# A change to a kernel

A Trainium2 kernel in raw Bass. Each change is traced through the code before it is run; then its result is given, and at the end why.

## The inputs

From the reference program:

~~~python
D_MODEL = 1024
BATCH = 1
SEQ = 1024
DEPTH = 1
DEC_BATCH = 8
DEC_SEQ = 1
PAST_LEN = 8192
PAGE_SIZE = 128
N_META = 16
MIX_WIDTH = D_MODEL
CONV_WIDTH = MIX_WIDTH // 2
CONV_K = 3
RWKV_WIDTH = MIX_WIDTH - CONV_WIDTH
RWKV_HEAD = 64
RWKV_HEADS = RWKV_WIDTH // RWKV_HEAD
W_LORA = 32
A_LORA = 32
G_LORA = 96
RW_COLS = 3 * RWKV_WIDTH + W_LORA + A_LORA + G_LORA
IN_COLS = 3 * CONV_WIDTH + RW_COLS
PEER_HEADS = 8
N_KEYS = 128
N_EXPERTS = N_KEYS * N_KEYS
PEER_TOPK = 16
QUERY_DIM = 256
HALF = QUERY_DIM // 2
PEER_BLOCK = 128
LN_EPS = 1e-5
GN_EPS = RWKV_HEAD * 1e-5
ALPHA = (2 * DEPTH) ** 0.25
BETA = (8 * DEPTH) ** -0.25
kernel_name = 'hymba_conv_rwkv7_peer_step'
_drawn_inputs = setup_inputs
def setup_inputs(seed: int = 0) -> dict:
    key = jax.random.key(seed)
    ks = jax.random.split(key, 32)
    f32 = jnp.float32
    nrm = lambda k, shape, s: jax.random.normal(k, shape, f32) * s
    L = DEPTH
    return {
        'x_prompt': nrm(ks[0], (BATCH, SEQ, D_MODEL), 1.0),
        'x_sample': nrm(ks[1], (DEC_BATCH, DEC_SEQ, D_MODEL), 1.0),
        'state_conv': nrm(ks[2], (L, DEC_BATCH, CONV_K - 1, CONV_WIDTH), 0.5),
        'state_shift': nrm(ks[3], (L, DEC_BATCH, D_MODEL), 1.0),
        'state_wkv': nrm(ks[4], (L, DEC_BATCH, RWKV_HEADS, RWKV_HEAD, RWKV_HEAD), 0.3),
        'meta_tokens': nrm(ks[5], (N_META, D_MODEL), 1.0),
        'ln_in_g': 1.0 + nrm(ks[6], (D_MODEL,), 0.02),
        'ln_in_b': nrm(ks[7], (D_MODEL,), 0.02),
        'w_in': nrm(ks[8], (L, D_MODEL, IN_COLS), D_MODEL ** -0.5),
        'conv_w': nrm(ks[9], (L, CONV_K, CONV_WIDTH), CONV_K ** -0.5),
        'mu': jax.random.uniform(ks[10], (L, RW_COLS), f32),
        'w0': jax.random.uniform(ks[11], (L, RWKV_WIDTH), f32, -3.0, 2.0),
        'w_up': nrm(ks[12], (L, W_LORA, RWKV_WIDTH), 0.5 * W_LORA ** -0.5),
        'a0': nrm(ks[13], (L, RWKV_WIDTH), 0.5),
        'a_up': nrm(ks[14], (L, A_LORA, RWKV_WIDTH), A_LORA ** -0.5),
        'g_up': nrm(ks[15], (L, G_LORA, RWKV_WIDTH), G_LORA ** -0.5),
        'k_k': 0.85 + nrm(ks[16], (L, RWKV_WIDTH), 0.05),
        'k_a': 1.0 + nrm(ks[17], (L, RWKV_WIDTH), 0.05),
        'r_k': nrm(ks[18], (L, RWKV_HEADS, RWKV_HEAD), 0.1),
        'gn_g': 1.0 + nrm(ks[19], (L, RWKV_WIDTH), 0.02),
        'gn_b': nrm(ks[20], (L, RWKV_WIDTH), 0.02),
        'w_o': nrm(ks[21], (L, MIX_WIDTH, D_MODEL), BETA * MIX_WIDTH ** -0.5),
        'ln1_g': 1.0 + nrm(ks[22], (L, D_MODEL), 0.02),
        'ln1_b': nrm(ks[23], (L, D_MODEL), 0.02),
        'w_q': nrm(ks[24], (L, D_MODEL, PEER_HEADS * QUERY_DIM), D_MODEL ** -0.5),
        'sub_keys': nrm(ks[25], (L, PEER_HEADS, 2, N_KEYS, HALF), HALF ** -0.5),
        'peer_u': nrm(ks[26], (L, N_EXPERTS, D_MODEL), D_MODEL ** -0.5),
        'peer_v': nrm(ks[27], (L, N_EXPERTS, D_MODEL), BETA),
        'ln2_g': 1.0 + nrm(ks[28], (L, D_MODEL), 0.02),
        'ln2_b': nrm(ks[29], (L, D_MODEL), 0.02),
    }
def setup_inputs(seed=0):
    import zlib
    import numpy as np
    out = dict(_drawn_inputs(seed))
    spreads = {}
    factors = {'k_k': 3.203, 'gn_g': 3.309, 'gn_b': 3.445, 'ln2_g': 2.708, 'ln2_b': 2.929}
    for name, (base, spread) in spreads.items():
        noise = np.random.default_rng([zlib.crc32(name.encode()), seed]).standard_normal(out[name].shape)
        drawn = base * np.exp(spread * noise) if base else spread * noise
        out[name] = __import__('jax').numpy.asarray(drawn.astype(out[name].dtype))
    for name, factor in factors.items():
        out[name] = (out[name] * factor).astype(out[name].dtype)
    return out
~~~

## The kernel

This version passes the check below. Parts that the changes do not touch are left out, as marked.

~~~python
from contextlib import ExitStack
import math
import concourse.bass as bass
from concourse import mybir
F32 = mybir.dt.float32
U32 = mybir.dt.uint32
ALU = mybir.AluOpType
ACT = mybir.ActivationFunctionType
AX_X = mybir.AxisListType.X
P = 128
D = 1024
KT = D // P
# ... lines 13 to 16 left out
RW = 512
PAIRS = RW // P
HD = 64
# ... lines 20 to 28 left out
CHUNK = 64
# ... lines 30 to 33 left out
GN_EPS = HD * 1e-5
ALPHA = 2.0 ** 0.25
LOG_DECAY = math.exp(-0.5)
PEER_HEADS = 8
N_KEYS = 128
TOPK = 16
# ... lines 40 to 42 left out
RING = 8
# ... lines 44 to 53 left out
    def step(ins):
        count[0] += 1
        ins.then_inc(sem, 1)
        eng.wait_ge(sem, count[0])
    return step
def input_phase(nc, t, d):
    ctx = ExitStack()
    with ctx:
# ... lines 62 to 70 left out
        turned = ctx.enter_context(nc.psum_tensor("turned", [P, 2, 512], F32))
        keys_ps = ctx.enter_context(nc.psum_tensor("keys_ps", [P, 2, 4, N_KEYS], F32))
        turned2 = ctx.enter_context(nc.psum_tensor("turned2", [P, 2, 512], F32))
        sem = lambda n: ctx.enter_context(nc.semaphore(n))
# ... lines 75 to 82 left out
        rows = [C_PROMPT] + [P] * TBLOCKS
# ... lines 84 to 137 left out
        def _(dve):
# ... lines 139 to 141 left out
            def statistics(i):
# ... lines 143 to 148 left out
                dve.tensor_scalar(rstd[0:n, s, :], moments[0:n, s, 1:2], LN_EPS, None, ALU.add).then_inc(var_ready, 1)
            statistics(0)
            for i in range(TILES):
# ... lines 152 to 159 left out
                dve.tensor_tensor(x, x, ln_gb[0:n, 1, :], ALU.add).then_inc(norm_ready, 1)
        @block.tensor
        def _(pe):
            pe.wait_ge(ident_done, 5)
            for i in range(TILES):
# ... lines 165 to 168 left out
                for half in range(2):
                    if i >= 1:
                        pe.wait_ge(turned_read, 2 * i - 1 + half)
                    buf = (turned, turned2)[half]
                    for k in range(4):
                        kt = half * 4 + k
# ... lines 175 to 188 left out
        def _(act):
            act_chain = ctx.enter_context(nc.semaphore("in_act_chain"))
# ... lines 191 to 195 left out
            for i in range(TILES):
# ... lines 197 to 200 left out
                for half in range(2):
                    buf = (turned, turned2)[half]
                    act.wait_ge(turned_ready, 2 * i + 1 + half)
                    act.activation(t.hT[:, half * 4:half * 4 + 4, c0:c0 + n],
                                   buf[:, 0, :].rearrange("p (k n) -> p k n", k=4)[:, :, 0:n], ACT.Copy).then_inc(turned_read, 1)
            act.wait_ge(turned_ready, 2 * TILES + 1)
            act.activation(t.par[:, :], turned[:, 1, 64:64 + PAR_COLS], ACT.Copy).then_inc(act_chain, 1)
            act.activation(t.conv_state[:, :, :], turned[:, 1, 0:64].rearrange("p (c n) -> p c n", c=4), ACT.Copy).then_inc(act_chain, 1)
            act.wait_ge(act_chain, 2)
            for g in range(HP // 4):
                act.wait_ge(keys_turned, g + 1)
                act.activation(t.keysT[:, 4 * g:4 * g + 4, :], keys_ps[:, g % 2, :, :], ACT.Copy).then_inc(keys_read, 1)
def project_phase(nc, t, d):
    ctx = ExitStack()
    with ctx:
        sb = lambda n, s: ctx.enter_context(nc.sbuf_tensor(n, s, F32))
        sem = lambda n: ctx.enter_context(nc.semaphore(n))
# ... lines 218 to 305 left out
        def _(act):
            done = signals(act)
            done(act.activation(t.samp[:, 5, 0:1, 0], t.ident[:, 0:1], ACT.Copy), act_chain)
            for i, (kind, c, _, m) in enumerate(jobs):
                if i in in_raw:
# ... lines 311 to 315 left out
                    act.sem_inc(job_read[i % 2], 1)
# ... lines 317 to 322 left out
                elif kind == "w":
# ... lines 324 to 327 left out
                    act.sem_inc(job_read[i % 2], 1)
                    act.wait_ge(sig_ready, c + 1)
                    act.activation(t.samp[:, 5, :, c], sig[:, 0:NS], ACT.Exp, scale=-LOG_DECAY).then_inc(act_chain, 1)
                elif kind == "a":
# ... lines 332 to 335 left out
                    act.sem_inc(job_read[i % 2], 1)
# ... lines 337 to 347 left out
        def _(dve):
# ... lines 349 to 356 left out
            def shift_mix(i, p, m, mu, out):
                dve.wait_ge(raw_ready, in_raw.index(i) + 1)
# ... lines 359 to 362 left out
            for i, (kind, c, _, m) in enumerate(jobs):
                al, be, ka, rh, vt = (x[:, c % 2, WKV_OFF:] for x in (alpha, beta, kappa, rho, vT))
                p = raw[:, in_raw.index(i) % 2, :] if i in in_raw else None
                if kind == "wa":
                    shift_mix(i, p, m, t.mu_lora[0:m, 0:1], lora_wa[:, :])
                    dve.sem_inc(lora_mixed, 1)
                elif kind == "gd":
                    shift_mix(i, p, m, t.mu_lora[0:m, 1:2], lora_g[0:m, :])
                    dve.sem_inc(lora_mixed, 1)
# ... lines 372 to 391 left out
                elif kind == "norm":
                    dve.wait_ge(raw_ready, in_raw.index(i) + 1)
# ... lines 394 to 408 left out
                elif kind == "v":
# ... lines 410 to 413 left out
                    dve.sem_inc(pair_ready, 1)
class Stages:
    def __init__(self, sem, names):
        self.sem, self.names = sem, names
        self.emitted = 0
    def start(self, eng):
        eng.sem_inc(self.sem, len(self.names))
# ... lines 421 to 424 left out
    def wait(self, eng, turn, *steps):
        steps = [(x, 0) if isinstance(x, str) else x for x in steps]
        eng.wait_ge(self.sem, turn * len(self.names) + max((1 - back) * len(self.names) + self.names.index(name) + 1
                                                         for name, back in steps))
def pick_experts(dve, step, rows, val, idx, k, best, expert):
# ... lines 430 to 432 left out
    flat, flat2 = k.sums[n].rearrange("p a b -> p (a b)"), k.sums2[n].rearrange("p a b -> p (a b)")
# ... lines 434 to 446 left out
def pick_tiles(nc, ctx, name):
    k = Tiles()
    k.sums = ctx.enter_context(nc.sbuf_tensor(name + "_sums", [P, TOPK, TOPK], F32))
    k.sums2 = ctx.enter_context(nc.sbuf_tensor(name + "_sums2", [P, TOPK, TOPK], F32))
    k.place = ctx.enter_context(nc.sbuf_tensor(name + "_place", [P, TOPK], U32))
    k.half = ctx.enter_context(nc.sbuf_tensor(name + "_half", [P, 2, TOPK], U32))
# ... lines 453 to 457 left out
class Stages:
    def __init__(self, sem, names):
        self.sem, self.names = sem, names
        self.emitted = 0
    def start(self, eng):
        eng.sem_inc(self.sem, len(self.names))
    def at(self, name):
        assert self.names[self.emitted % len(self.names)] == name, name
        self.emitted += 1
        return self.sem
    def value(self, turn, *steps):
        steps = [(x, 0) if isinstance(x, str) else x for x in steps]
        return turn * len(self.names) + max((1 - back) * len(self.names) + self.names.index(name) + 1 for name, back in steps)
def steady_phase(nc, t, d):
    ctx = ExitStack()
    with ctx:
        sb = lambda n, s, dt=F32: ctx.enter_context(nc.sbuf_tensor(n, s, dt))
        sem = lambda n: ctx.enter_context(nc.semaphore(n))
        H = PEER_HEADS
        flat = lambda x: x.rearrange("p a b -> p (a b)")
        N_CONSTS = 28
        NW = 4
        k = pick_tiles(nc, ctx, "ep")
        u, v = t.rings[:, 0:RING, :], t.rings[:, RING:2 * RING, :]
        diag = sb("diag", [P, RING, P])
        idx = sb("idx", [P, 4, TOPK], U32)
# ... lines 484 to 490 stand in the diff
        al2, be2, ka2, rh2, vt2 = (ops[:, j] for j in range(5))
        o = sb("wkv_o", [P, PAIRS, P])
        yc, lora = sb("yc_block", [P, PAIRS, P]), sb("lora_block", [G_LORA, P])
        tile = lambda n: sb(n, [P, PAIRS, CHUNK])
        ud, ue, nd, r_, q_ = (tile(n) for n in ("ud", "ue", "nd", "r_", "q_"))
        shared = sb("front_shared", [P, 6, PAIRS, CHUNK])
        g_ka, g_br, g_kr, be_t, ka_t, v_t = (shared[:, i] for i in range(6))
        rk, square, gn_std = (shared[:, 2 * i:2 * i + 2].rearrange("p a c n -> p (a c n)").rearrange("p (c n) -> p c n", c=PAIRS) for i in range(3))
# ... lines 499 to 501 left out
        eye, upper, upper_eq = sb("eye", [P, CHUNK]), sb("upper", [P, CHUNK]), sb("upper_eq", [P, CHUNK])
        upper_in, upper_out, lower_in = sb("upper_in", [P, CHUNK]), sb("upper_out", [P, CHUNK]), sb("lower_in", [P, CHUNK])
# ... lines 504 to 507 left out
        others = sb("others", [P, N_KEYS])
# ... lines 509 to 521 left out
        samp_rows, samp_vecs, samp_sa = diag[0:R, 0:2, :], per_head(diag[0:BH, 2:5, :]), diag[0:BH, 5, 0:HD]
        samp_o, z_rows = sb("samp_o", [BH, 2, HD]), y[0:NS + 2, 0:CONVW]
        PER = P // NS
        EACH = SLOTS // PER
        assert EACH == RING
        samp_top = flat(ops[:, 0]).rearrange("p (j h a k) -> p j h a k", j=2, h=H, a=2)
        samp_val, samp_place = samp_top[:, 0], samp_top[:, 1]
        samp_best, samp_ex, samp_total = (ops[0:NS, 1, i, :].rearrange("p (h k) -> p h k", h=H) for i in range(3))
        samp_total = samp_total[:, :, 0:1]
        samp_expert = sb("samp_expert", [NS, H, TOPK], U32)
        samp_idx, samp_gate, samp_hu = sb("samp_idx", [P, EACH], U32), sb("samp_gate", [P, EACH]), sb("samp_hu", [P, EACH])
        by_token = sb("by_token", [P, NS])
# ... lines 534 to 541 stand in the diff
        consts, const_loaded, ops_loaded, h_loaded = sem("st_consts"), sem("st_const_loaded"), sem("ops_loaded"), sem("h_loaded")
        x_taken, turn_chain, block_chain, start_chain = sem("x_taken"), sem("turn_chain"), sem("block_chain"), sem("start_chain")
        picked, dots, gelu_ready, act_ready, diag_ready, v_used = (
            sem("picked"), sem("dots"), sem("gelu_ready"), sem("act_ready"), sem("diag_ready"), sem("v_used"))
        exp_ready, sum_read, var_ready, std_ready, y_ready, y_stored, y_free = (
            sem("exp_ready"), sem("sum_read"), sem("ep_var"), sem("ep_std"), sem("ep_y"), sem("ep_y_stored"), sem("y_free"))
        waited_pool, waited_dve, waited_pe, waited_sp = (sem(f"waited_{e}") for e in ("pool", "dve", "pe", "sp"))
# ... lines 549 to 562 left out
        HALVES = [["U", "N", "BT", "U2", "N2", "KA", "R1", "U4", "Q1", "N4", "KT", "R2", "U8", "Q2", "N8"],
                  ["VT", "R3", "Q3", "BR", "MT", "M", "KR", "M2", "Z1", "X", "Z", "SA", "S", "O"]]
        PRODUCTS = HALVES[0] + HALVES[1]
        products = Stages(sem("wkv_products"), PRODUCTS)
        copies = Stages(sem("wkv_copies"), ["be_t", "u2", "n2", "u4", "n4", "ka_t", "u8", "n8", "v_t", "mt", "m", "m2", "xx", "sa", "o"])
        vectors = Stages(sem("wkv_vectors"), ["ud", "r", "nd", "q", "ue", "g_ka", "r1", "q1", "r2", "q2", "r3", "q3", "g_br", "g_kr",
                                              "z1", "z", "s_sum", "s"])
        reader = {"U": (vectors, "ue"), "N": (vectors, "nd"), "BT": (copies, "be_t"), "U2": (copies, "u2"), "N2": (copies, "n2"),
# ... lines 571 to 575 left out
        front_pe = Stages(sem("front_pe"), ["mean", "bonus", "gate", "var", "mix", "turned"]
                          + [n for j in range(HP) for n in (f"q{j}", f"s{j}")])
        front_act = Stages(sem("front_act"), ["square", "gn_std", "ln_std", "h1T"] + [f"q{j}" for j in range(HP)])
        front_dve = Stages(sem("front_dve"), ["rk0", "rk", "centred", "bonus", "var", "inv", "scaled", "gain", "offset", "plus", "y",
# ... lines 580 to 589 stand in the diff
            return [j for j in range(HP) if SCORE_SLOTS[j] == (n - 6) * TOPK + s - back]
        def over_turns(eng, a_turn, finish):
            a_turn(0, 0, None, sums=False)
            with eng.Fori(0, TBLOCKS - 1) as b:
# ... lines 594 to 645 left out
        def _(sp):
# ... lines 647 to 664 left out
            def load_wq(nb):
                for j in range(HP):
                    sp.wait_ge(front_pe.sem, front_pe.value(nb, f"q{j - NW}" if j >= NW else (f"q{j + HP - NW}", 1)))
                    sp.sem_inc(waited_sp, 1)
# ... lines 669 to 683 left out
            for j, n in enumerate(("ln1_g", "ln1_b")):
                sp.dma_start(ln1_gb[:, j, :], d[n][0:1, :].broadcast_to([P, D])).then_inc(const_loaded, 16)
            for j, n in enumerate(("ln2_g", "ln2_b")):
                sp.dma_start(ln2_gb[:, j, :], d[n][0:1, :].broadcast_to([P, D])).then_inc(const_loaded, 16)
# ... lines 688 to 699 left out
            for kt in range(KT):
                sp.dma_start(w_o[:, kt, :], d["w_o"][0, kt * P:(kt + 1) * P, :]).then_inc(const_loaded, 16)
            for n in range(8, 3 * PAIRS):
                load_conv_w(n)
            for stored in conv_stored:
                sp.wait_ge(stored, 16 * 3 * PAIRS // 2)
# ... lines 706 to 711 left out
            sp.sem_inc(y_free, 1)
            def after_norm(nb):
                sp.wait_ge(front_dve.sem, front_dve.value(nb, "y"))
                sp.sem_inc(waited_sp, 1)
                sp.wait_ge(front_pe.sem, front_pe.value(nb, "mix"))
                sp.sem_inc(waited_sp, 1)
            def store_y(b):
                sp.wait_ge(y_ready, b + 1)
                sp.sem_inc(waited_sp, 1)
                sp.dma_start(d["y_prompt"][0, bass.ds(b * P, P), :], y[:, :]).then_inc(y_stored, 16)
                sp.wait_ge(y_stored, b * 16 + 16)
                sp.sem_inc(waited_sp, 1)
                sp.sem_inc(y_free, 1)
            after_norm(0)
            load_block(1)
            sp.wait_ge(x_taken, 1)
            load_h(1)
            with sp.Fori(0, TBLOCKS - 2) as b:
# ... lines 730 to 732 left out
                sp.wait_ge(x_taken, b + 2)
                sp.sem_inc(waited_sp, 1)
# ... lines 735 to 740 left out
            sp.wait_ge(x_taken, TBLOCKS)
# ... lines 742 to 747 left out
            sp.wait_ge(front_dve.sem, front_dve.value(TBLOCKS, "h1"))
            sp.dma_start(d["h1_rows"], h[0:NS, :]).then_inc(h1_stored, 16)
            sp.wait_ge(h1_stored, 16)
            for b in range(NS):
                sp.dma_start(x_samp[b * PER:(b + 1) * PER, :], d["h1_rows"][b:b + 1, :].broadcast_to([PER, D])).then_inc(x_samp_loaded, 16)
# ... lines 753 to 762 left out
            sp.wait_ge(state_stored, 16 * PAIRS)
        @block.gpsimd
        def _(pool):
# ... lines 766 to 821 left out
            def a_turn(turn, n, nb, sums=True, dots_left=True, new_block=None):
                last = n == H - 1 and isinstance(turn, int)
                for s in range(TOPK):
                    own = s + RING < TOPK
                    row = (s + RING) % TOPK
                    if dots_left:
# ... lines 828 to 832 left out
                        pool.sem_inc(waited_pool, 1)
                        index = samp_idx[:, row:row + 1] if last and not own else idx[:, (n if own else n + 1) % 4, row:row + 1]
                        gather(pool, u[:, s % RING, :], d["peer_u"][0], index).then_inc(u_landed[s % RING], 16)
                    if sums or not own:
                        pool.wait_ge(v_used, turn * TOPK + s - RING + 1)
                        pool.sem_inc(waited_pool, 1)
                        index = idx[:, (n - 1 if own else n) % 4, row:row + 1] if own or dots_left else samp_idx[:, row:row + 1]
                        gather(pool, v[:, s % RING, :], d["peer_v"][0], index).then_inc(v_landed[s % RING], 16)
            over_turns(pool, a_turn, lambda b: None)
        @block.tensor
        def _(pe):
            def chunk_step(ci, name, dst):
# ... lines 845 to 852 stand in the diff
                        pe.wait_ge(vectors.sem, vectors.value(ci, *V))
                    if A:
                        pe.wait_ge(copies.sem, copies.value(ci, *A))
                    pe.sem_inc(waited_pe, 1)
                    for c in range(PAIRS):
                        for head in range(2):
                            rows = slice(head * HD, (head + 1) * HD)
# ... lines 860 to 862 left out
                    last.then_inc(products.at(name), 1)
# ... lines 864 to 876 left out
            def norm_slot(nb, s, rows):
                if s == 0:
                    if rows == P:
                        pe.wait_ge(copies.sem, copies.value(nb * 2 + 2, "o"))
# ... lines 881 to 889 stand in the diff
                        pe.wait_ge(ops_loaded, 160 + 112)
                        pe.wait_ge(samp_copied, 3)
                    for c in range(PAIRS):
                        last = pe.matmul(bank[2][:, c * P:(c + 1) * P], g_up[:, c * P:(c + 1) * P], lora[:, :], start=True, stop=True)
                    last.then_inc(front_pe.at("gate"), 1)
# ... lines 895 to 903 stand in the diff
                    y_in = yc[:, kt, :] if kt < PAIRS else o[:, kt - PAIRS, :]
                    for half in range(2):
                        last = pe.matmul(wide_ps[0:rows, half, :], y_in[:, 0:rows], w_o[:, kt, half * 512:(half + 1) * 512],
                                         start=(kt == 0), stop=(kt == KT - 1))
                    if kt == KT - 1:
                        last.then_inc(front_pe.at("mix"), 1)
            def turn_h1(nb, rows):
                pe.wait_ge(front_dve.sem, front_dve.value(nb, "h1"))
                pe.sem_inc(waited_pe, 1)
                for kt in range(KT):
                    last = pe.transpose(bank[kt // 4][:, (kt % 4) * P:(kt % 4) * P + rows], h[0:rows, kt * P:(kt + 1) * P],
                                        t.ident[0:rows, 0:rows])
                last.then_inc(front_pe.at("turned"), 1)
            def query(nb, j, rows):
                pe.wait_ge(wq_loaded[j % NW], (nb * (HP // NW) + j // NW + 1) * 16)
                pe.wait_ge(front_act.sem, front_act.value(nb, f"q{j - 2}" if j >= 2 else "h1T"))
                pe.sem_inc(waited_pe, 1)
                for kt in range(KT):
                    last = pe.matmul(bank[2 + j % 2][:, 0:rows], w_q[:, j % NW, kt, :], h1T[:, kt, 0:rows],
                                     start=(kt == 0), stop=(kt == KT - 1))
# ... lines 924 to 931 stand in the diff
            def front_slot(nb, n, s):
                rows, n = rows_and_stage(nb, n)
                if n <= 4 and rows == P:
                    if n == 1 and s == 0:
                        if not (isinstance(nb, int) and nb == 0):
                            pe.wait_ge(ops_loaded, nb * 112 + 160 + 112)
                        pe.wait_ge(front_dve.sem, front_dve.value(nb, (f"top{HP - 1}", 1)))
                        pe.sem_inc(waited_pe, 1)
# ... lines 940 to 944 left out
                elif (n, s) == (1, 0):
                    pe.wait_ge(front_dve.sem, front_dve.value(nb, (f"top{HP - 1}", 1)))
# ... lines 947 to 967 left out
            def a_turn(turn, n, nb, sums=True, dots_left=True, new_block=None):
                head = (n - 1) % H
                for s in range(TOPK):
                    if sums:
                        if n == 1 and s == 0:
                            pe.wait_ge(sum_read, nb)
                        pe.wait_ge(v_landed[s % RING], (turn * 2 + s // RING - 1) * 16)
# ... lines 975 to 983 left out
                if not dots_left:
                    pe.wait_ge(front_dve.sem, front_dve.value(TBLOCKS, f"top{HP - 1}"))
# ... lines 986 to 995 left out
            for half in range(2):
                pe.transpose(bank[half][0:R, 0:P], samp[:, half * R:(half + 1) * R], t.ident[:, :]).then_inc(samp_turned, 1)
            pe.sem_inc(v_used, RING)
            pe.sem_inc(sum_read, 1)
# ... lines 1000 to 1002 left out
            def conv_slot(n):
                for m in range(conv_first(n), conv_first(n + 1)):
                    unit, kt = m // KT, m % KT
# ... lines 1006 to 1031 left out
        def _(act):
            def chunk_step(ci, name, dst):
                copied = {"BT": be_t, "U2": u2, "N2": n2, "U4": u4, "N4": n4, "KT": ka_t, "U8": u8, "N8": n8, "VT": v_t, "MT": mt,
                          "M": m_, "M2": m2, "X": xx, "SA": sa, "O": o[:, :, dst:dst + CHUNK]}
                if name in copied:
                    act.wait_ge(products.sem, products.value(ci, name))
                    act.activation(copied[name][:, :, :], ps(name), ACT.Copy).then_inc(copies.at(reader[name][1]), 1)
            def front_slot(nb, n, s):
# ... lines 1040 to 1042 left out
                elif (n, s) == (1, 0):
                    act.wait_ge(state_turned, 1)
                    act.activation(flat(s_out), bank[0][:, 0:PAIRS * HD], ACT.Copy).then_inc(state_out, 1)
                    act.wait_ge(samp_turned, 4)
                    for hd in range(2):
                        r = slice(hd * HD, (hd + 1) * HD)
                        src = bank[1][r, 0:BH].rearrange("p (b c h) -> p h c b", b=NS, c=PAIRS)[:, hd]
                        act.activation(o[r, :, 0:NS], src, ACT.Copy).then_inc(samp_copied, 1)
                elif (n, s) == (5, 2):
                    act.wait_ge(front_dve.sem, front_dve.value(nb, "centred"))
                    act.activation(flat(square), flat(o), ACT.Square).then_inc(front_act.at("square"), 1)
                elif (n, s) == (5, 4):
                    act.wait_ge(front_dve.sem, front_dve.value(nb, "var"))
                    act.activation(flat(gn_std), flat(gn_std), ACT.Sqrt).then_inc(front_act.at("gn_std"), 1)
                elif (n, s) == (5, 14):
                    act.wait_ge(front_dve.sem, front_dve.value(nb, "ln_var"))
                    act.activation(rs1[0:rows, :], rs1[0:rows, :], ACT.Sqrt).then_inc(front_act.at("ln_std"), 1)
                elif (n, s) == (6, 0):
# ... lines 1061 to 1067 stand in the diff
                        act.wait_ge(front_pe.sem, front_pe.value(nb, f"q{j}"))
                        act.activation(q[:, j % 2, 0:rows], bank[2 + j % 2][:, 0:rows], ACT.Copy).then_inc(front_act.at(f"q{j}"), 1)
                elif (n, s) == (10, 4):
                    act.wait_ge(samp_diff, 1)
# ... lines 1072 to 1075 left out
            def a_turn(turn, n, nb, sums=True, dots_left=True, new_block=None):
                par = n % 2
                last = n == H - 1 and isinstance(turn, int)
                for s in range(TOPK):
                    if sums:
# ... lines 1081 to 1083 left out
                        act.activation(diag[:, s % RING, :], t.ident[:, :], ACT.Copy, scale=act_v[:, 1 - par, s:s + 1]).then_inc(diag_ready, 1)
# ... lines 1085 to 1096 left out
                else:
                    act.wait_ge(act_ready, turn + 1)
                    for e in range(EACH):
                        act.wait_ge(v_used, turn * TOPK + e + 1)
                        act.activation(diag[:, e, 0:NS], by_token[:, :], ACT.Copy, scale=samp_hu[:, e:e + 1]).then_inc(diag_ready, 1)
# ... lines 1102 to 1106 left out
            for half in range(2):
                act.wait_ge(samp_turned, half + 1)
                act.activation(samp_rows[:, half, :], bank[half][0:R, 0:P], ACT.Copy).then_inc(samp_copied, 1)
            def conv_slot(n):
                unit = finished_unit(n)
                if unit is not None:
                    c, third, kind = unit_of(unit)
                    i = unit // 3
                    if kind == "cg":
# ... lines 1116 to 1118 left out
                        act.activation(conv_cg[:, i % 2, :], out_ps[:, unit % 2, 0:COLS3], ACT.Copy).then_inc(cg_ready, 1)
# ... lines 1120 to 1127 left out
            act.activation(z_rows, bank[2][0:NS + 2, :], ACT.Copy).then_inc(samp_copied, 1)
# ... lines 1129 to 1135 left out
        def _(dve):
# ... lines 1137 to 1142 left out
            def chunk_step(ci, name, dst):
                def masked(step, out, mask):
                    dve.wait_ge(products.sem, products.value(ci, name))
                    dve.tensor_tensor(out[:, :, :], ps(name), wide(mask), ALU.mult).then_inc(vectors.at(step), 1)
                def plus_eye(step, out, x, x_step):
                    dve.wait_ge(vectors.sem, vectors.value(ci, x_step))
                    dve.tensor_tensor(out[:, :, :], x[:, :, :], wide(eye), ALU.add).then_inc(vectors.at(step), 1)
                def plus(step, out, own):
                    dve.wait_ge(products.sem, products.value(ci, name))
                    dve.wait_ge(vectors.sem, vectors.value(ci, own))
                    dve.tensor_tensor(out[:, :, :], ps(name), out[:, :, :], ALU.add).then_inc(vectors.at(step), 1)
# ... lines 1154 to 1162 left out
                elif name == "BT":
                    dve.tensor_tensor(ue[:, :, :], ps("U"), wide(upper_out), ALU.mult).then_inc(vectors.at("ue"), 1)
# ... lines 1165 to 1169 left out
                elif name == "S":
                    dve.wait_ge(products.sem, products.value(ci, "S"))
                    dve.tensor_tensor(st_new[:, :, :], ps("S"), st[:, :, :], ALU.add).then_inc(vectors.at("s_sum"), 1)
                elif name == "O":
                    dve.wait_ge(products.sem, products.value(ci, "O"))
                    dve.wait_ge(vectors.sem, vectors.value(ci, "s_sum"))
                    dve.tensor_tensor(st[:, :, :], st_new[:, :, :], t.p_end[:, :, bass.ds(ci, 1)].broadcast_to([P, PAIRS, CHUNK]),
                                      ALU.mult).then_inc(vectors.at("s"), 1)
            def front_step(nb, name, ins):
                ins.then_inc(front_dve.at(name), 1)
                dve.wait_ge(front_dve.sem, front_dve.value(nb, name))
                dve.sem_inc(waited_dve, 1)
            def norm_slot(nb, s, rows):
                def per_pair(n):
                    i = PARAMS.index(n) * PAIRS
                    return t.par[:, i:i + PAIRS].unsqueeze(2).broadcast_to([P, PAIRS, P])
                of, vf, sf = flat(o), flat(vt2), flat(gn_std)
                hr, n = h[0:rows, :], slice(0, rows)
                if s == 0:
                    if rows == P:
                        dve.wait_ge(copies.sem, copies.value(nb * 2 + 2, "o"))
                    front_step(nb, "rk0", dve.tensor_tensor(flat(rk), flat(rh2), flat(ka2), ALU.mult))
# ... lines 1192 to 1204 stand in the diff
                    front_step(nb, "scaled", dve.tensor_tensor(of, of, sf, ALU.mult))
                elif s == 6:
                    front_step(nb, "gain", dve.tensor_tensor(o[:, :, :], o[:, :, :], per_pair("gn_g"), ALU.mult))
                    front_step(nb, "offset", dve.tensor_tensor(o[:, :, :], o[:, :, :], per_pair("gn_b"), ALU.add))
# ... lines 1209 to 1215 stand in the diff
                    front_step(nb, "sum", dve.scalar_tensor_tensor(out=hr, in0=hr, scalar=ALPHA, in1=flat(wide_ps[n, :, :]), op0=ALU.mult, op1=ALU.add))
                elif s == 13:
                    front_step(nb, "bn0", dve.bn_stats(st1[n, 0:6], hr[:, 0:512]))
                    front_step(nb, "bn1", dve.bn_stats(st1[n, 6:12], hr[:, 512:1024]))
                    front_step(nb, "aggr", dve.bn_aggr(mo1[n, :], st1[n, :]))
                    front_step(nb, "ln_var", dve.tensor_scalar(rs1[n, :], mo1[n, 1:2], LN_EPS, None, ALU.add))
                elif s == 14:
                    dve.wait_ge(front_act.sem, front_act.value(nb, "ln_std"))
                    front_step(nb, "ln_inv", dve.reciprocal(rs1[n, :], rs1[n, :]))
                    front_step(nb, "ln_x", dve.tensor_scalar(hr, hr, mo1[n, 0:1], rs1[n, :], ALU.subtract, ALU.mult))
                elif s == 15:
                    front_step(nb, "ln_g", dve.tensor_tensor(hr, hr, ln1_gb[n, 0, :], ALU.mult))
                    front_step(nb, "h1", dve.tensor_tensor(hr, hr, ln1_gb[n, 1, :], ALU.add))
            def top16(nb, j, rows):
# ... lines 1230 to 1232 left out
                dve.wait_ge(front_pe.sem, front_pe.value(nb, f"s{j}"))
                dve.sem_inc(waited_dve, 1)
# ... lines 1235 to 1240 left out
            def front_slot(nb, n, s):
# ... lines 1242 to 1255 left out
                elif (n, s) == (10, 4):
                    dve.sem_inc(samp_picked, 1)
# ... lines 1258 to 1263 left out
            def pick(turn, par, head, step):
                step(pick_experts(dve, step, P, t.top_val[:, head], t.top_idx[:, head], k, best[:, par, :], idx[:, head % 4, :]))
                step(dve.tensor_scalar(neg_max[:, par, :], best[:, par, 0:1], -1.0, None, ALU.mult))
                dve.sem_inc(picked, 1)
            def counted(sem, base):
                n = [0]
                def step(ins):
                    n[0] += 1
                    ins.then_inc(sem, 1)
                    dve.wait_ge(sem, base + n[0])
                    dve.sem_inc(waited_dve, 1)
                return step, n
            def a_turn(turn, n, nb, sums=True, dots_left=True, new_block=None):
# ... lines 1277 to 1283 stand in the diff
                    for e in range(EACH):
                        dve.wait_ge(u_landed[e], (turn * 2 + 1) * 16)
                        dve.tensor_tensor_reduce(u[:, e, :], u[:, e, :], x_samp, 1.0, 0.0, ALU.mult, ALU.add,
                                                 samp_hu[:, e:e + 1]).then_inc(dots, 1)
                    dve.wait_ge(samp_gelu, 1)
                    dve.wait_ge(samp_idx_loaded, 32)
                    dve.tensor_tensor(samp_hu[:, :], samp_hu[:, :], samp_gate[:, :], ALU.mult).then_inc(act_ready, 1)
# ... lines 1291 to 1297 stand in the diff
                    elif n == 0 and isinstance(turn, int) and turn == 0:
                        front_rest(front_slot, s)
                step, steps = counted(turn_chain, turn * TURN_STEPS)
                dve.wait_ge(exp_ready, turn + 1)
# ... lines 1302 to 1305 left out
                if not (isinstance(turn, int) and n >= H - 2):
                    if sums:
                        dve.wait_ge(v_used, turn * TOPK - TOPK + RING)
                        dve.sem_inc(waited_dve, 1)
                    pick(turn + 2, par, (n + 2) % H, step)
                    assert steps[0] == TURN_STEPS, steps
                else:
# ... lines 1313 to 1325 stand in the diff
                dve.tensor_tensor(y[:, :], flat(out_ps[:, :, :]), res[:, :], ALU.add).then_inc(sum_read, 1)
                dve.wait_ge(sum_read, b + 2)
                step(dve.bn_stats(stats[:, 0:6], y[:, 0:512]))
                step(dve.bn_stats(stats[:, 6:12], y[:, 512:1024]))
                step(dve.bn_aggr(moments[:, :], stats[:, :]))
                dve.tensor_scalar(rstd[:, :], moments[:, 1:2], LN_EPS, None, ALU.add).then_inc(var_ready, 1)
# ... lines 1332 to 1335 left out
                dve.tensor_tensor(y[:, :], y[:, :], ln2_gb[:, 1, :], ALU.add).then_inc(y_ready, 1)
                if not last:
                    dve.sem_inc(block_chain, BLOCK_STEPS - 1 - n[0])
# ... lines 1339 to 1345 left out
            def conv_slot(n):
# ... lines 1347 to 1357 left out
                if kind == "hv" and not taps:
# ... lines 1359 to 1361 left out
                    dve.sem_inc(conv_read, 1)
# ... lines 1363 to 1379 left out
                elif kind == "bg" and not taps:
                    dve.wait_ge(conv_done, unit + 1)
                    done(dve.tensor_tensor(y_out, product_ps, y_out, ALU.mult), conv_y_ready)
                    dve.sem_inc(conv_read, 1)
# ... lines 1384 to 1390 left out
            dve.wait_ge(v_used, TBLOCKS * H * TOPK + EACH + RING)
# ... lines 1392 to 1415 left out
def build(nc, d):
    t = Tiles()
    outer = ExitStack()
    with outer:
        sb = lambda n, s: outer.enter_context(nc.sbuf_tensor(n, s, F32))
        t.h_stored, t.spilled = (
            [outer.enter_context(nc.semaphore(f"{n}{i}")) for i in range(c)]
            for n, c in (("h_stored", 3), ("spilled", 2)))
        t.lora_spilled = outer.enter_context(nc.semaphore("lora_spilled"))
        t.samp_state_stored = outer.enter_context(nc.semaphore("samp_state_stored"))
        t.ident, t.head_ones = sb("ident", [P, P]), sb("head_ones", [P, P])
# ... lines 1427 to 1468 left out
~~~

## The check

Each version is built for the chip and then run in the instruction-level simulator with its race detector on. The run must end, and the outputs must be finite and agree with the reference within bounds. A version can fail by a data race, a semaphore race, a deadlock, NaN or inf, wrong values, a read of memory that it has not written, or a refusal by the build. The simulator fills memory that was never written with NaN and refuses most reads of bytes that still belong to an earlier tile.

## Change 1, to the kernel above

~~~diff
--- before.py
+++ after.py
@@ -484,7 +484,7 @@
         best, neg_max = sb("head_best", [P, 2, TOPK]), sb("neg_max", [P, 2, 1])
         ex, total = sb("head_ex", [P, 2, TOPK]), sb("head_total", [P, 2, 1])
         hu, act_v = sb("hu", [P, 2, TOPK]), sb("act_v", [P, 2, TOPK])
-        x, res, y = sb("x_rows", [P, D]), sb("res", [P, D]), sb("y_rows", [P, D])
+        res, y = sb("res", [P, D]), sb("y_rows", [P, D])
         ln2_gb, ln1_gb = sb("ln2_gb", [P, 2, D]), sb("ln1_gb", [P, 2, D])
         stats, moments, rstd = sb("ep_stats", [P, 12]), sb("ep_moments", [P, 2]), sb("ep_rstd", [P, 1])
         ops = sb("ops", [P, 5, PAIRS, P])
@@ -534,8 +534,11 @@
         y_samp, x_samp = w_o[0:NS, 0, :], w_o[:, 1, :]
         SAMPLE_HEADS = {(8, 2): 0, (8, 7): 1, (8, 12): 2, (9, 2): 3, (9, 7): 4, (9, 12): 5, (10, 1): 6, (10, 3): 7}
         out_ps = ctx.enter_context(nc.psum_tensor("ep_ps", [P, 2, 512], F32))
-        bank = [ctx.enter_context(nc.psum_tensor(f"front_ps{i}", [P, 512], F32)) for i in range(4)]
-        wide_ps = ctx.enter_context(nc.psum_tensor("front_wide", [P, 2, 512], F32))
+        front_ps = ctx.enter_context(nc.psum_tensor("front_ps", [P, 4, 512], F32))
+        bank = [front_ps[:, i, :] for i in range(4)]
+        wide_ps = front_ps[:, 0:2, :]
+        x_ps = ctx.enter_context(nc.psum_tensor("x_ps", [P, 2, 512], F32))
+        x = flat(x_ps[:, :, :])
         u_landed = [sem(f"u_landed{s}") for s in range(RING)]
         v_landed = [sem(f"v_landed{s}") for s in range(RING)]
         wq_loaded = [sem(f"wq_loaded{s}") for s in range(NW)]
@@ -580,10 +583,10 @@
                                               "sum", "bn0", "bn1", "aggr", "ln_var", "ln_inv", "ln_x", "ln_g", "h1"]
                            + [f"{n}{j}" for j in range(HP) for n in ("max", "place", "others", "max2_", "place2_", "top")])
         def ps(name):
-            i = PRODUCTS.index(name) % 6
-            return (bank[i] if i < 4 else wide_ps[:, i - 4])[:, 0:PAIRS * CHUNK].rearrange("p (c n) -> p c n", c=PAIRS)
+            i = PRODUCTS.index(name) % 4
+            return bank[i][:, 0:PAIRS * CHUNK].rearrange("p (c n) -> p c n", c=PAIRS)
         def score_ps(j):
-            return (wide_ps[:, 0], wide_ps[:, 1], bank[0], bank[1])[j % 4]
+            return bank[j % 2]
         SCORE_SLOTS = [1 + (2 * TOPK - 4) * j // (HP - 1) for j in range(HP)]
         assert SCORE_SLOTS[-1] + 1 < 2 * TOPK
         def queries(n, s, back=0):
@@ -845,8 +848,8 @@
                 al, be, ka, rh, vt = (x[:, :, dst:dst + CHUNK] for x in (al2, be2, ka2, rh2, vt2))
                 def product(name, pairs, V=(), A=()):
                     i = PRODUCTS.index(name)
-                    stages, step = reader[PRODUCTS[i - 6] if i >= 6 else PRODUCTS[i + 6 * ((len(PRODUCTS) - 1 - i) // 6)]]
-                    bank_read = (step, 0 if i >= 6 else 1)
+                    stages, step = reader[PRODUCTS[i - 4] if i >= 4 else PRODUCTS[i + 4 * ((len(PRODUCTS) - 1 - i) // 4)]]
+                    bank_read = (step, 0 if i >= 4 else 1)
                     V = list(V) + ([bank_read] if stages is vectors else [])
                     A = list(A) + ([bank_read] if stages is copies else [])
                     if V:
@@ -881,9 +884,9 @@
                         pe.wait_ge(vectors.sem, vectors.value(nb * 2 + 2, "s"))
                     pe.wait_ge(front_dve.sem, front_dve.value(nb, "rk"))
                     pe.sem_inc(waited_pe, 1)
-                    pe.matmul(bank[0][:, :], t.head_ones[:, :], flat(o), start=True, stop=True).then_inc(front_pe.at("mean"), 1)
+                    pe.matmul(bank[0], t.head_ones[:, :], flat(o), start=True, stop=True).then_inc(front_pe.at("mean"), 1)
                 elif s == 1:
-                    pe.matmul(bank[1][:, :], t.head_ones[:, :], flat(rk), start=True, stop=True).then_inc(front_pe.at("bonus"), 1)
+                    pe.matmul(bank[1], t.head_ones[:, :], flat(rk), start=True, stop=True).then_inc(front_pe.at("bonus"), 1)
                 elif s == 2:
                     if isinstance(nb, int) and nb == 0:
                         pe.wait_ge(const_loaded, 16 * (KT + 5))
@@ -895,9 +898,12 @@
                 elif s == 3:
                     pe.wait_ge(front_act.sem, front_act.value(nb, "square"))
                     pe.sem_inc(waited_pe, 1)
-                    pe.matmul(bank[3][:, :], t.head_ones[:, :], flat(square), start=True, stop=True).then_inc(front_pe.at("var"), 1)
+                    pe.matmul(bank[3], t.head_ones[:, :], flat(square), start=True, stop=True).then_inc(front_pe.at("var"), 1)
                 elif s - 4 < KT:
                     kt = s - 4
+                    if kt == 0:
+                        pe.wait_ge(front_dve.sem, front_dve.value(nb, "bonus"))
+                        pe.sem_inc(waited_pe, 1)
                     if kt == PAIRS:
                         pe.wait_ge(front_dve.sem, front_dve.value(nb, "y"))
                         pe.sem_inc(waited_pe, 1)
@@ -924,8 +930,8 @@
                 last.then_inc(front_pe.at(f"q{j}"), 1)
             def key_scores(nb, j, rows):
                 pe.wait_ge(front_act.sem, front_act.value(nb, f"q{j}"))
-                if j >= 4:
-                    pe.wait_ge(front_dve.sem, front_dve.value(nb, f"others{j - 4}"))
+                if j >= 2:
+                    pe.wait_ge(front_dve.sem, front_dve.value(nb, f"others{j - 2}"))
                 pe.sem_inc(waited_pe, 1)
                 pe.matmul(score_ps(j)[0:rows, 0:N_KEYS], q[:, j % 2, 0:rows], t.keysT[:, j, :],
                           start=True, stop=True).then_inc(front_pe.at(f"s{j}"), 1)
@@ -1061,7 +1067,7 @@
                     act.wait_ge(front_pe.sem, front_pe.value(nb, "turned"))
                     for half in range(2):
                         ins = act.activation(h1T[:, 4 * half:4 * half + 4, 0:rows],
-                                             bank[half][:, :].rearrange("p (k n) -> p k n", k=4)[:, :, 0:rows], ACT.Copy)
+                                             bank[half].rearrange("p (k n) -> p k n", k=4)[:, :, 0:rows], ACT.Copy)
                     ins.then_inc(front_act.at("h1T"), 1)
                 elif n in (6, 7):
                     for j in queries(n, s):
@@ -1192,13 +1198,13 @@
                     front_step(nb, "rk", dve.tensor_tensor(rk[:, :, :], rk[:, :, :], per_pair("r_k"), ALU.mult))
                 elif s == 1:
                     dve.wait_ge(front_pe.sem, front_pe.value(nb, "mean"))
-                    front_step(nb, "centred", dve.scalar_tensor_tensor(out=of, in0=bank[0][:, :], scalar=-1.0 / HD, in1=of, op0=ALU.mult, op1=ALU.add))
+                    front_step(nb, "centred", dve.scalar_tensor_tensor(out=of, in0=bank[0], scalar=-1.0 / HD, in1=of, op0=ALU.mult, op1=ALU.add))
                 elif s == 2:
                     dve.wait_ge(front_pe.sem, front_pe.value(nb, "bonus"))
-                    front_step(nb, "bonus", dve.tensor_tensor(vf, bank[1][:, :], vf, ALU.mult))
+                    front_step(nb, "bonus", dve.tensor_tensor(vf, bank[1], vf, ALU.mult))
                 elif s == 3:
                     dve.wait_ge(front_pe.sem, front_pe.value(nb, "var"))
-                    front_step(nb, "var", dve.tensor_scalar(sf, bank[3][:, :], 1.0 / HD, GN_EPS, ALU.mult, ALU.add))
+                    front_step(nb, "var", dve.tensor_scalar(sf, bank[3], 1.0 / HD, GN_EPS, ALU.mult, ALU.add))
                 elif s == 5:
                     dve.wait_ge(front_act.sem, front_act.value(nb, "gn_std"))
                     front_step(nb, "inv", dve.reciprocal(sf, sf))
@@ -1209,7 +1215,7 @@
                 elif s == 7:
                     front_step(nb, "plus", dve.tensor_tensor(of, of, vf, ALU.add))
                     dve.wait_ge(front_pe.sem, front_pe.value(nb, "gate"))
-                    front_step(nb, "y", dve.tensor_tensor(of, bank[2][:, :], of, ALU.mult))
+                    front_step(nb, "y", dve.tensor_tensor(of, bank[2], of, ALU.mult))
                 elif s == 12:
                     dve.wait_ge(h_loaded, nb * 16 + 16)
                     dve.wait_ge(front_pe.sem, front_pe.value(nb, "mix"))
@@ -1277,7 +1283,7 @@
                 par = n % 2
                 if new_block is not None:
                     step, _ = counted(block_chain, (new_block - 1) * BLOCK_STEPS)
-                    step(dve.tensor_scalar(res[:, :], x[:, :], ALPHA, None, ALU.mult))
+                    step(dve.tensor_scalar(res[:, :], x, ALPHA, None, ALU.mult))
                     take_rows(new_block)
                 if not dots_left:
                     dve.wait_ge(x_samp_loaded, 16 * NS)
@@ -1291,7 +1297,7 @@
                     return
                 for s in range(TOPK):
                     dve.wait_ge(u_landed[s % RING], (turn * 2 + s // RING + 1) * 16)
-                    dve.tensor_tensor_reduce(u[:, s % RING, :], u[:, s % RING, :], x[:, :], 1.0, 0.0, ALU.mult, ALU.add,
+                    dve.tensor_tensor_reduce(u[:, s % RING, :], u[:, s % RING, :], x, 1.0, 0.0, ALU.mult, ALU.add,
                                              hu[:, par, s:s + 1]).then_inc(dots, 1)
                     if nb is not None:
                         front_slot(nb, n, s)
@@ -1313,13 +1319,13 @@
                     dve.sem_inc(turn_chain, TURN_STEPS - steps[0])
             def take_rows(b):
                 dve.wait_ge(front_pe.sem, front_pe.value(b, "turned"))
-                dve.tensor_copy(x[:, :], h[:, :]).then_inc(x_taken, 1)
+                dve.tensor_copy(x, h[:, :]).then_inc(x_taken, 1)
                 dve.wait_ge(x_taken, b + 1)
             def finish(b):
                 last = isinstance(b, int)
                 step, n = counted(block_chain, b * BLOCK_STEPS + 1)
                 if last:
-                    dve.tensor_scalar(res[:, :], x[:, :], ALPHA, None, ALU.mult).then_inc(block_chain, 1)
+                    dve.tensor_scalar(res[:, :], x, ALPHA, None, ALU.mult).then_inc(block_chain, 1)
                     dve.wait_ge(block_chain, b * BLOCK_STEPS + 1)
                 dve.wait_ge(v_used, (b + 1) * (H * TOPK) + RING)
                 dve.wait_ge(y_free, b + 1)
~~~

### Trace

1. The diff in order.
 - Hunk 1: SBUF tensor `x_rows` is dropped.
 - Hunk 2: four `front_ps{i}` tensors and `front_wide` become one `front_ps` [P,4,512]. `bank[i]` is bank i of it, `wide_ps` is banks 0 and 1 of it, and `x` becomes the flat view of `x_ps` [P,2,512].
 - Hunk 3: `ps` takes the product index mod 4, `score_ps` takes j mod 2.
 - Hunk 4: product bank waits go back 4 products instead of 6.
 - Hunk 5: `mean`, `bonus` use `bank[0]`, `bank[1]` directly.
 - Hunk 6: `var` likewise, and PE gets a wait on `bonus` at kt 0 plus a `waited_pe` increment.
 - Hunk 7: `key_scores` waits for `others{j - 2}` from j = 2.
 - Hunks 8 to 10: the h1T copy and the DVE reads drop `[:, :]`.
 - Hunks 11 to 13: the DVE uses of `x` in residual, dot, copy and finish lose their slices.

2. PSUM space. `out_ps` is 2 banks, `front_ps` 4 × 2 KiB = 4 banks, `x_ps` 2 banks. That makes 8 banks, all of PSUM and not more. Each `[:, i, :]` is 512 fp32, exactly one bank, so every matmul output stays within one. SBUF shrinks by 4 KiB per partition.

3. Are the operands on `x` legal? `dve.tensor_copy(x, h[:, :])` writes fp32 to PSUM from DVE, a 4-byte write, which the Trainium skill's PSUM page permits. `tensor_tensor_reduce(u[...], u[...], x, ...)` has one PSUM input; `u` is in `t.rings` and `hu` is SBUF. The page warns that a second PSUM input reads as zeros, and there is none here. `tensor_scalar(res, x, ALPHA...)` has a single input. The `sum` step reads `hr` (SBUF) and `wide_ps`. No printed Pool instruction or DMA names `x`; `x_samp` is a slice of `w_o`. Operand rules are met.

4. Is `x` defined before use and written before read? The generator `for x in (al2, be2, ...)` has its own scope, as does the parameter of `plus_eye`. The new definition sits after lines 509 to 521, which are left out; a use there cannot be seen. The first write is `take_rows`, which waits `turned` and then waits `x_taken` at b+1 before later DVE reads. At a new block `step(dve.tensor_scalar(res, x...))` waits on its own completion before `take_rows(new_block)` overwrites. All printed accessors of the two banks are DVE, so no other engine is seen in them. SP reloads `h` only after `x_taken`, as its waits show.

5. Product banks. PRODUCTS has 15 + 14 = 29 names. For i = 0: 0 + 4·7 = 28, `O`. For i = 1: 1 + 4·6 = 25, `Z`. For i = 2: 26, `SA`. For i = 3: 27, `S`. Those are the last users of banks 0, 1, 2, 3, in the previous chunk, with back = 1. For i = 4 (`N2`) the previous user is 0 (`U`), reader `ue`, back 0. For i = 14 (`N8`) it is 10 (`KT`), copy `ka_t`. For i = 28 it is 24 (`X`), copy `xx`. Indices and turns agree. Chunk 0 is served by `start`, which pre-increments a full round.

6. Did product i lose an order when its wait for reader(i-6) vanished? Product i-2, earlier on the same engine, now waits for that same reader before being issued, so the new order contains the old one.

7. Can the shorter ring close a cycle? It needs reader(i-4) to sit behind a DVE or ACT wait for product i or later. ACT copies each product in its own slot. `ue` reads `U` (0) at slot `BT` (2), before `N2` (4), and its vectors position is fifth, after `ud, r, nd, q`; those need U and N only. `masked` and `plus` read `ps(name)` in their own slot, and `s_sum` reads at S. The lines giving the rest of the reader table and the z steps are left out; the vectors order `z1, z` puts them by slot 25 at most, while product 27 is the first that needs Z1's bank. No cycle is found in what is printed.

8. The norm stage, where the aliasing bites most. After the last chunk PE waits for `o` and `s`, so banks 0 and 3 have been read; banks 1 (`Z`) and 2 (`SA`) were consumed to produce them. `mean` goes to bank 0, `bonus` to 1, `gate` to 2, `var` to 3. At s = 4 `mix` starts in banks 0 and 1. Could it overwrite mean or bonus unread, or collide with DVE? The added line `pe.wait_ge(front_dve.sem, front_dve.value(nb, "bonus"))` stands before the kt 0 matmuls. `front_dve` order is rk0, rk, centred, bonus, and `front_step` waits each completion, so bonus implies centred. Both reads are finished.

9. The mix group stays open s = 4 to 11. Meanwhile DVE reads bank 3 (`var`) and bank 2 (`gate` at s = 7), neither of them 0 or 1. PE writes nothing else in banks 0 and 1 in stage 5 as printed, so no second `start` clears the bits. `sum` at s = 12 waits `mix`. `turn_h1` waits `h1`, which follows `sum`, before transposing into banks 0 and 1.

10. Does the new wait deadlock? PE slot 4 waits for DVE slot 2. Pool's v gather of slot s waits v_used = turn·16 + s − 7, which is the count after PE's sum in slot s of that turn (8 + 16(turn−1) + s + 1). So the u row of DVE slot σ, which is gathered at Pool slot σ−8 behind the v gather of slot σ−9, needs PE only up to slot σ−9. The row of DVE slot 2 needs a PE slot of the previous turn, and its `bonus` read needs PE slot 1 of the same turn. PE already waited for `square` (from centred) one slot earlier. It advances.

11. Scores. `h1T` reads banks 0 and 1; s0 and s1 are written after `q0`, `q1` on `front_act`, both beyond `h1T`. Queries use banks 2 and 3, whose gate and var reads precede `h1`. Score j shares its bank with j−2 and waits `others{j-2}`. Is `others` the last read of the scores? The body of `top16` is left out; the old wait named the same step, and a stage at which `others` is built is a copy with the maxima replaced, whose later steps read the copy.

12. Cycle in the scores? SCORE_SLOTS = 1,2,4,6,8,10,12,14,15,17,19,21,23,25,27,29. The smallest gap from j−2 to j is 3 (12 to 15, 14 to 17, 1 to 4). The `SCORE_SLOTS[-1] + 1` assertion suggests that DVE follows by one slot, still before PE's slot for j. By step 10 DVE may trail PE without needing it, so this closes as well.

13. Next block: at n = 1, s = 0 PE waits `top{HP-1}` of the previous turn, after every score read; banks 2 and 3 were emptied by `q14`, `q15`, which s14 and s15 waited for. The sample path waits the same at (1, 0), then fills banks 0 and 1, read by `state_out` and `samp_copied`. Its mix takes the added bonus wait too. Start-up transposes use bank 0, 1, 2, the same banks that U, N, BT already took.

14. Conv slots use `out_ps`; `product_ps` is defined in a left-out line. If some unseen conv line used `wide_ps` beside `bank`, the alias would matter; no printed conv line does.

15. Views: `flat(wide_ps[n, :, :])` covers adjacent banks, `bank[half].rearrange("p (k n) -> p k n")` is a plain 512 split, and `bank[2][0:NS + 2, :]` slices a view. Values and dtypes are unchanged.

16. Weighing: no fault was found. The riskiest new access is the mix matmul into banks 0 and 1 where mean and bonus lay, closed by the added wait on `bonus`; next the score in bank j % 2, closed by `others{j - 2}`. The residual doubt lies in left-out lines. The forecast is that the version passes.

Verdict before the run: it passes the check (chance of passing: 84 in 100).

### Result

The version passed the check. It also gave the right result on a Trainium2 chip.

## Why change 1 passed

A near version failed with a data race:

~~~text
PsumBankConflict: PSUM bank conflict (core 0): PE WRITE(front_ps) and the earlier DVE READ(front_ps) both use PSUM bank 2, partitions 0-31, and nothing orders them: the earlier instruction is DVE instruction #244 and engine PE is only synchronized with DVE instructions through #242.
Prior Instruction I-11060 : DVE TensorTensor out=[dt.float32@ue_set:[[256, 128], [1, 256]]] in=[dt.float32@front_ps_set:[[2048, 128], [1, 256]], dt.float32@upper_out_set:[[64, 128], [0, 4], [1, 64]]] op=AluOpType.mult  update:S[wkv_vectors]++1
[cut]
~~~

From that version to this one:

~~~diff
--- before.py
+++ after.py
@@ -584,8 +584,8 @@
                            + [f"{n}{j}" for j in range(HP) for n in ("max", "place", "others", "max2_", "place2_", "top")])
         def ps(name):
-            i = PRODUCTS.index(name) % 6
-            return front_ps[:, i % 4, i // 4 * 256:i // 4 * 256 + PAIRS * CHUNK].rearrange("p (c n) -> p c n", c=PAIRS)
+            i = PRODUCTS.index(name) % 4
+            return bank[i][:, 0:PAIRS * CHUNK].rearrange("p (c n) -> p c n", c=PAIRS)
         def score_ps(j):
-            return front_ps[:, j % 2, j % 4 // 2 * 256:j % 4 // 2 * 256 + N_KEYS]
+            return bank[j % 2]
         SCORE_SLOTS = [1 + (2 * TOPK - 4) * j // (HP - 1) for j in range(HP)]
         assert SCORE_SLOTS[-1] + 1 < 2 * TOPK
@@ -849,6 +849,6 @@
                 def product(name, pairs, V=(), A=()):
                     i = PRODUCTS.index(name)
-                    stages, step = reader[PRODUCTS[i - 6] if i >= 6 else PRODUCTS[i + 6 * ((len(PRODUCTS) - 1 - i) // 6)]]
-                    bank_read = (step, 0 if i >= 6 else 1)
+                    stages, step = reader[PRODUCTS[i - 4] if i >= 4 else PRODUCTS[i + 4 * ((len(PRODUCTS) - 1 - i) // 4)]]
+                    bank_read = (step, 0 if i >= 4 else 1)
                     V = list(V) + ([bank_read] if stages is vectors else [])
                     A = list(A) + ([bank_read] if stages is copies else [])
@@ -931,6 +931,6 @@
             def key_scores(nb, j, rows):
                 pe.wait_ge(front_act.sem, front_act.value(nb, f"q{j}"))
-                if j >= 4:
-                    pe.wait_ge(front_dve.sem, front_dve.value(nb, f"others{j - 4}"))
+                if j >= 2:
+                    pe.wait_ge(front_dve.sem, front_dve.value(nb, f"others{j - 2}"))
                 pe.sem_inc(waited_pe, 1)
                 pe.matmul(score_ps(j)[0:rows, 0:N_KEYS], q[:, j % 2, 0:rows], t.keysT[:, j, :],
~~~

The shorter product ring was the easiest place to break. `ps` maps product i to `bank[i % 4]`, so `N2` (index 4) takes the bank of `U` (index 0). The matching wait looks up `reader[PRODUCTS[i - 4] if i >= 4 ...]`: for `N2` that is `(vectors, "ue")`, and PE waits until DVE has read `U`.

The near version packed six half-bank slots into the same four banks, `front_ps[:, i % 4, i // 4 * 256:...]`, but kept the six-back wait. `N2` then lay in the other half of `U`'s bank and waited for the reader of `O` (4 + 6·4 = 28). The message shows this: the earlier read is `ue_set` with `upper_out_set`, DVE #244, while PE is synchronized only through #242. The PE instruction is not named; it is likely `N2`. In the vectors order `ud, r, nd, q, ue`, #242 fits `nd`. Physical bank 2 is likely `front_ps` bank 0, behind the two banks of `out_ps`.

The deciding rule is in the message and in the Trainium skill's PSUM page: two engines must be ordered per bank and quadrant, even on disjoint columns. The near `score_ps` shared banks in halves with a four-back wait too; that conflict is not run. The `others{j - 2}` wait covers it here.

The trace in hindsight. Step 5 decided it: it recounts the last user of each bank four products back and finds that index and turn agree, with `ue` guarding `N2`. Steps 8, 11 and 13 close the norm, score and next-block reuse. Steps 4, 7, 11, 12 and 14 rested partly on left-out lines: other uses of `x`, the rest of `reader`, the body of `top16`, the DVE score slots and `product_ps`. The pass settles these for the checked run: no conflict, unwritten read or deadlock arose from them.

To carry over. When products kept in separate PSUM banks are moved onto fewer banks, recount each producer's wait by whole bank, not by byte range, including the wrap into the next round: disjoint halves of one bank still need the PE write ordered after the other engine's read.
